# A change to a kernel

A Trainium2 kernel in Tile. Each change is traced through the code before it is run; then its result is given, and at the end why.

## The inputs

From the reference program:

~~~python
D_MODEL = 1024
BATCH = 1
SEQ = 2048
DEPTH = 1
CHUNK = 64
POOL_WIDTH = 1024
POOL_WINDOWS = (2, 4, 8, 16)
POOL_GROUPS = len(POOL_WINDOWS)
POOL_GROUP_WIDTH = POOL_WIDTH // POOL_GROUPS
HGRN_WIDTH = 1024
HGRN_EXPAND = 128
HGRN_HEADS = HGRN_WIDTH // HGRN_EXPAND
HGRN_HEAD_V = HGRN_WIDTH // HGRN_HEADS
MIX_WIDTH = POOL_WIDTH + HGRN_WIDTH
IN_WIDTH = 2 * POOL_WIDTH + 4 * HGRN_WIDTH
EPS = 1e-6
kernel_name = "hybrid_pool_hgrn2_adaln_block"
_drawn_inputs = setup_inputs
def setup_inputs(seed: int = 0) -> dict:
    key = jax.random.key(seed)
    ks = jax.random.split(key, 12)
    f32 = jnp.float32
    x = jax.random.normal(ks[0], (BATCH, SEQ, D_MODEL), f32)
    c = jax.random.normal(ks[1], (BATCH, D_MODEL), f32)
    norm_pre_w = 1.0 + 0.05 * jax.random.normal(ks[2], (DEPTH, D_MODEL), f32)
    ada_w = 0.5 * D_MODEL ** -0.5 * jax.random.normal(ks[3], (DEPTH, D_MODEL, 3 * D_MODEL), f32)
    ada_b = 0.01 * jax.random.normal(ks[4], (DEPTH, 3 * D_MODEL), f32)
    w_in = D_MODEL ** -0.5 * jax.random.normal(ks[5], (DEPTH, D_MODEL, IN_WIDTH), f32)
    pool_w = POOL_GROUP_WIDTH ** -0.5 * jax.random.normal(
        ks[6], (DEPTH, POOL_GROUPS, POOL_GROUP_WIDTH, POOL_GROUP_WIDTH), f32)
    pool_scale = 1.0 + 0.05 * jax.random.normal(ks[7], (DEPTH, POOL_WIDTH), f32)
    hgrn_lower_bounds = 0.5 * jax.random.normal(ks[8], (DEPTH, HGRN_WIDTH), f32)
    hgrn_norm_w = 1.0 + 0.05 * jax.random.normal(ks[9], (DEPTH, HGRN_HEAD_V), f32)
    w_out = MIX_WIDTH ** -0.5 * jax.random.normal(ks[10], (DEPTH, MIX_WIDTH, D_MODEL), f32)
    norm_post_w = 1.0 + 0.05 * jax.random.normal(ks[11], (DEPTH, D_MODEL), f32)
    return {"x": x, "c": c, "norm_pre_w": norm_pre_w, "ada_w": ada_w, "ada_b": ada_b,
            "w_in": w_in, "pool_w": pool_w, "pool_scale": pool_scale,
            "hgrn_lower_bounds": hgrn_lower_bounds, "hgrn_norm_w": hgrn_norm_w,
            "w_out": w_out, "norm_post_w": norm_post_w}
def setup_inputs(seed=0):
    import zlib
    import numpy as np
    out = dict(_drawn_inputs(seed))
    spreads = {}
    factors = {'ada_b': 4.513, 'pool_scale': 5.579, 'hgrn_norm_w': 4.362, 'norm_post_w': 3.601}
    for name, (base, spread) in spreads.items():
        noise = np.random.default_rng([zlib.crc32(name.encode()), seed]).standard_normal(out[name].shape)
        drawn = base * np.exp(spread * noise) if base else spread * noise
        out[name] = __import__('jax').numpy.asarray(drawn.astype(out[name].dtype))
    for name, factor in factors.items():
        out[name] = (out[name] * factor).astype(out[name].dtype)
    return out
~~~

## The kernel

This version passes the check below.

~~~python
from contextlib import nullcontext
import numpy as np
import concourse.bacc as bacc
import concourse.bass as bass
from concourse import mybir
from concourse.bass_utils import run_bass_kernel_spmd
from concourse.masks import make_identity
from concourse.tile import TileContext
F32 = mybir.dt.float32
F32R = mybir.dt.float32r
BF16 = mybir.dt.bfloat16
U8 = mybir.dt.uint8
AF = mybir.ActivationFunctionType
ALU = mybir.AluOpType
PSUM = bass.MemoryType.PSUM
DRAM = bass.MemoryType.DRAM
P = 128
D = 1024
KB = D // P
KH = KB // 2
T = 2048
DEPTH = 1
HALF = 1024
BLK = 512
C = 128
NC_ = BLK // C
HEADS = 8
WINDOWS = (2, 4, 8, 16)
GW = 256
EPS = 1e-6
U0, G0, Q0, F0, V0, H0 = 0, 1024, 2048, 3072, 4096, 5120
MB = 16
L_ = 16
def view(ap, offset, dims):
    return bass.AP(tensor=ap.tensor, offset=ap.offset + offset, ap=[ap.ap[0]] + [list(d) for d in dims])
def build(nc, tc, a):
    w_in = a["w_in"][0].rearrange("(k p) n -> p k n", p=P)
    w_out = a["w_out"][0].rearrange("(k p) n -> p k n", p=P)
    ada_w = a["ada_w"][0].rearrange("(p j) n -> p j n", j=KB)
    x = a["x"][0]
    out = a["out"][0]
    with tc.tile_pool(name="dram", bufs=1, space=DRAM) as dram, \
            tc.tile_pool(name="const", bufs=1) as cp, \
            tc.tile_pool(name="big", bufs=1) as big, \
            tc.tile_pool(name="psum", bufs=1, space=PSUM) as pp:
        wup = dram.tile([D, D], F32, name="wup")
        mix = dram.tile([T // P, P, MB, P], F32, name="mix")
        hsd = dram.tile([8, P, KH, BLK], F32, name="hsd")
        gnrow = dram.tile([1, D], F32, name="gnrow")
        def s_tile(name, shape=(P, 2, BLK), dt=F32R):
            return big.tile(list(shape), dt, name=name, tag="s", bufs=28)
        def w_tile(name):
            return big.tile([P, 2, BLK], F32R, name=name, tag="w", bufs=6)
        def raw_tile(name, shape, dt=F32):
            return big.tile(shape, dt, name=name, tag="raw", bufs=2)
        def bank(tag, shape=(P, BLK)):
            bufs = {"mm": 3, "lv": 2, "o": 1, "kv": 1, "tp": 1}[tag]
            return pp.tile(list(shape), F32, name="ps_" + tag, tag="ps_" + tag, bufs=bufs)
        ident = cp.tile([P, P], F32, name="ident")
        make_identity(nc, ident)
        ones_r = cp.tile([P, P], F32R, name="ones_r")
        ones = ones_r.bitcast(F32)
        nc.vector.memset(ones, 1.0)
        mhalf = cp.tile([P, 4], F32, name="mhalf")
        nc.vector.memset(mhalf, -0.5)
        rc = cp.tile([P, 4, 16], F32, name="rc")
        for g, w in enumerate(WINDOWS):
            for t in range(w - 1):
                nc.gpsimd.memset(rc[:, g, t:t + 1], float(np.float32(w) / np.float32(t + 1)))
        accs = []
        for i in range(2):
            t_ = cp.tile([P, NC_, C], F32, name=f"attn{i}")
            d_ = cp.tile([P, NC_, 32], F32, name=f"diag{i}")
            nc.gpsimd.memset(t_, 0.0)
            nc.gpsimd.memset(d_, 0.0)
            accs.append((t_, d_))
        state = [cp.tile([P, P], F32, name=f"state{h}") for h in range(HEADS)]
        halo = cp.tile([P, KB, L_], F32, name="halo")
        nc.gpsimd.memset(halo, 0.0)
        vec = cp.tile([P, 64], F32, name="vec")
        af = cp.tile([P, KB], F32, name="af")
        lb = cp.tile([P, KB], F32, name="lb")
        omlb = cp.tile([P, KB], F32, name="omlb")
        def rstd_of(ss, n, inv):
            nc.gpsimd.tensor_scalar(ss, ss, inv, EPS, ALU.mult, ALU.add)
            nc.gpsimd.tensor_tensor(ss, ss, mhalf[:, 0:n], ALU.pow)
        loads = []
        def load(dst, src):
            with tc.issue_after(loads[-1]) if loads else nullcontext():
                loads.append(nc.sync.dma_start(dst, src).ins)
        def modulate(eng, dst, src, k):
            if eng is nc.scalar:
                nc.scalar.activation(dst, src, AF.Identity, scale=af[:, k:k + 1], bias=sh[:, k:k + 1])
            else:
                eng.tensor_scalar(dst, src, af[:, k:k + 1], sh[:, k:k + 1], ALU.mult, ALU.add)
        def part(hi, lo, raw):
            nc.scalar.copy(hi, raw)
            nc.vector.tensor_tensor(lo, raw, hi.bitcast(F32), ALU.subtract)
        wsp_cm = tc.tile_pool(name="wsp", bufs=1)
        wsp = wsp_cm.__enter__()
        ws_cm = tc.tile_pool(name="ws", bufs=1)
        ws = ws_cm.__enter__()
        def short(name, tag, bufs=1, n=BLK, pool=None):
            return (pool or wsp).tile([P, n], F32, name=name, tag=tag, bufs=bufs)
        masks = {0: cp.tile([P, P], U8, name="mask0"), 1: cp.tile([P, 64], U8, name="mask1")}
        nc.vector.tensor_copy(masks[0], ident)
        nc.vector.tensor_copy(masks[1], ident.rearrange("p (n two) -> p n two", two=2)[:, :, 0])
        mt = wsp.tile([P, 64], F32, name="mt", tag="hx", bufs=1)
        for m in (2, 4, 8, 16):
            n = 64 // m
            mv = mt.rearrange("p (n m) -> p n m", m=m)
            nc.gpsimd.memset(mt, 1.0)
            nc.gpsimd.affine_select(out=mv, in_=mv, compare_op=ALU.is_ge, fill=0.0, base=0,
                                    pattern=[[-2 * m, n], [0, m]], channel_multiplier=1)
            nc.gpsimd.affine_select(out=mv, in_=mv, compare_op=ALU.is_ge, fill=0.0, base=m - 1,
                                    pattern=[[2 * m, n], [0, m]], channel_multiplier=-1)
            masks[m] = cp.tile([P, 16], U8, name=f"mask{m}")
            for q in range(4):
                qs = slice(q * 32, (q + 1) * 32)
                nc.vector.tensor_copy(masks[m][qs], mt[qs, q * 16:(q + 1) * 16])
        wup_v = wup.rearrange("(k p) n -> p k n", p=P)
        names = ("A11", "S1", "S2", "A12", "S3", "S4", "A22")
        S = {}
        stage = {(b, h): [s_tile("xn", dt=F32) for _ in range(2)] for b in range(2) for h in range(2)}
        stage[1, 1][1] = ws.tile([P, 2, BLK], F32, name="xn", tag="qk", bufs=3)
        def operand(raws):
            r = []
            for raw in raws:
                hi, lo = s_tile("hi"), s_tile("lo")
                for k in range(2):
                    part(hi[:, k], lo[:, k], raw[:, k])
                    r.append((hi[:, k], lo[:, k]))
            return r
        def fold_pool(g):
            raw = raw_tile("wraw", [P, KB, GW])
            load(raw, w_in[:, :, U0 + g * GW:U0 + (g + 1) * GW])
            pw = ws.tile([P, 2, GW], F32, name="pw", tag="f", bufs=2)
            load(pw, a["pool_w"][0, g].rearrange("(b p) n -> p b n", p=P))
            pwh = ws.tile([P, 2, GW], F32R, name="pwh", tag="v", bufs=2)
            pwl = ws.tile([P, 2, GW], F32R, name="pwl", tag="g", bufs=2)
            nc.gpsimd.tensor_copy(pwh, pw)
            nc.gpsimd.tensor_tensor(pwl, pw, pwh.bitcast(F32), ALU.subtract)
            wuT = {}
            wo = [s_tile("wo", (P, 4, GW), F32) for _ in range(2)]
            for k4 in range(0, KB, 4):
                for b in range(2):
                    ps = bank("lv")
                    for k in range(4):
                        nc.tensor.transpose(ps[:, k * P:(k + 1) * P], raw[:, k4 + k, b * P:(b + 1) * P], ident)
                    w = wuT[b, k4] = w_tile("wuT")
                    part(w[:, 0], w[:, 1], ps)
                for k2 in range(k4, k4 + 4, 2):
                    ps = bank("mm", (P, 2, GW))
                    for k in range(2):
                        ds = slice((k2 - k4 + k) * P, (k2 - k4 + k + 1) * P)
                        for b in range(2):
                            w = wuT[b, k4]
                            nc.tensor.matmul(ps[:, k], w[:, 0, ds], pwh[:, b], start=b == 0, stop=False)
                            nc.tensor.matmul(ps[:, k], w[:, 0, ds], pwl[:, b], start=False, stop=False)
                            nc.tensor.matmul(ps[:, k], w[:, 1, ds], pwh[:, b], start=False, stop=b == 1)
                    nc.scalar.copy(wo[k4 // 4][:, k2 - k4:k2 - k4 + 2], ps)
            def store():
                for k4 in range(2):
                    nc.sync.dma_start(wup_v[:, k4 * 4:k4 * 4 + 4, g * GW:(g + 1) * GW], wo[k4])
            return store
        ct = cp.tile([P, KB], F32, name="ct")
        load(ct, a["c"][0].rearrange("(p j) -> p j", j=KB))
        rows = wsp.tile([P, P], F32, name="rows", tag="w0", bufs=1)
        nc.vector.memset(rows, 0.0)
        nc.scalar.dma_start(rows[0:8], a["norm_pre_w"][0].rearrange("(k p) -> k p", p=P))
        nc.scalar.dma_start(rows[8:32], a["ada_b"][0].rearrange("(k p) -> k p", p=P))
        nc.scalar.dma_start(rows[32:40], a["hgrn_lower_bounds"][0].rearrange("(k p) -> k p", p=P))
        nc.scalar.dma_start(rows[40:48], a["pool_scale"][0].rearrange("(k p) -> k p", p=P))
        nc.scalar.dma_start(rows[48:49], a["hgrn_norm_w"])
        b0 = cp.tile([P, KB], F32, name="b0")
        mx = cp.tile([P, KB], F32, name="mx")
        sm = cp.tile([P, KB], F32, name="sm")
        vps = bank("tp", (P, P))
        nc.tensor.transpose(vps, rows, ident)
        nc.vector.tensor_copy(vec, vps[:, 0:64])
        nc.vector.tensor_copy(b0, vec[:, 32:40])
        nc.vector.tensor_copy(mx, b0)
        nc.vector.tensor_tensor(b0, b0, mx, ALU.subtract)
        nc.scalar.activation(b0, b0, AF.Exp)
        nc.vector.tensor_copy(sm, b0)
        nc.vector.reciprocal(sm, sm)
        nc.vector.tensor_tensor(sm, b0, sm, ALU.mult)
        nc.vector.tensor_tensor(lb, sm, sm, ALU.subtract)
        nc.vector.tensor_scalar(omlb, lb, -1.0, 1.0, ALU.mult, ALU.add)
        sc = cp.tile([P, KB], F32, name="sc")
        nc.scalar.activation(sc, ct, AF.Sigmoid)
        nc.vector.tensor_tensor(sc, sc, ct, ALU.mult)
        acc = [ws.tile([P, D], F32, name="acc", tag="qk", bufs=3) for _ in range(2)]
        def ada_part(half, j0):
            for j in range(j0, j0 + 2):
                t_ = s_tile("ada", (P, D), F32)
                load(t_, ada_w[:, j, half * D:(half + 1) * D])
                with tc.high_priority():
                    if j == 0:
                        nc.vector.tensor_scalar(acc[half], t_, sc[:, 0:1], None, ALU.mult)
                    else:
                        nc.vector.scalar_tensor_tensor(acc[half], t_, sc[:, j:j + 1], acc[half], ALU.mult, ALU.add)
        def first_x(s):
            xt = [s_tile("xt", (P, D), F32) for _ in range(2)]
            for i in range(2):
                load(xt[i], x[s * 256 + i * P:s * 256 + (i + 1) * P])
            with tc.high_priority():
                ss = wsp.tile([P, 2], F32, name="ss", tag="ss", bufs=4)
                for i in range(2):
                    junk = wsp.tile([P, D], BF16, name="junk", tag="wh", bufs=1)
                    nc.scalar.activation(junk, xt[i], AF.Square, accum_out=ss[:, i:i + 1])
                rstd_of(ss, 2, 1.0 / D)
                for i in range(2):
                    nc.vector.tensor_scalar(xt[i], xt[i], ss[:, i:i + 1], None, ALU.mult)
                for k in range(0, KB, 2):
                    ps = bank("kv" if k % 4 else "tp", (P, 2, 2 * P))
                    for kk in range(2):
                        for i in range(2):
                            nc.tensor.transpose(ps[:, kk, i * P:(i + 1) * P], xt[i][:, (k + kk) * P:(k + kk + 1) * P], ident)
                    nc.scalar.copy(stage[s // 2, k // KH][k % KH // 2][:, :, s % 2 * 256:(s % 2 + 1) * 256], ps)
        folded = [fold_pool(0), fold_pool(1)]
        ada_part(1, 0)
        ada_part(1, 2)
        folded.append(fold_pool(2))
        first_x(0)
        ada_part(1, 4)
        ada_part(1, 6)
        first_x(1)
        ada_part(0, 0)
        ada_part(0, 2)
        first_x(2)
        folded.append(fold_pool(3))
        first_x(3)
        ada_part(0, 4)
        ada_part(0, 6)
        mod = bank("o", (P, 2, KB))
        sh = cp.tile([P, KB], F32, name="sh")
        with tc.high_priority():
            for half in (1, 0):
                for k in range(KB):
                    nc.tensor.matmul(mod[:, half, k:k + 1], acc[half][:, k * P:(k + 1) * P], ones[:, 0:1],
                                     start=True, stop=True)
                if half:
                    nc.vector.tensor_tensor(af, mod[:, 1], vec[:, 16:24], ALU.add)
                    nc.vector.scalar_tensor_tensor(af, af, 1.0, vec[:, 0:8], ALU.add, ALU.mult)
                else:
                    nc.vector.tensor_tensor(sh, mod[:, 0], vec[:, 8:16], ALU.add)
        def granule(parts, ld=nc.sync.dma_start):
            raw = raw_tile("wraw", [P, KB, 2 * P])
            for i, (src, c0) in enumerate(parts):
                ld(raw[:, :, i * P:(i + 1) * P], src[:, :, c0:c0 + P])
            B11, B12 = raw[:, 0:KH, 0:P], raw[:, 0:KH, P:]
            B21, B22 = raw[:, KH:, 0:P], raw[:, KH:, P:]
            T1 = big.tile([P, KH, P], F32, name="T1", tag="tt", bufs=1)
            def put(src):
                w = w_tile("w")
                wv = w.rearrange("p s (k n) -> p s k n", n=P)
                part(wv[:, 0], wv[:, 1], src)
                return wv
            r = [put(B11)]
            nc.gpsimd.tensor_tensor(T1, B12, B11, ALU.subtract)
            r.append(put(T1))
            nc.gpsimd.tensor_tensor(B12, B22, B12, ALU.subtract)
            nc.gpsimd.tensor_tensor(B11, B22, T1, ALU.subtract)
            r.append(put(B11))
            r.append(put(B21))
            r.append(put(B12))
            r.append(put(B22))
            nc.gpsimd.tensor_tensor(B21, B21, B11, ALU.subtract)
            r.append(put(B21))
            return r
        def product(ps, w, s, start):
            for k in range(KH):
                for a_, b_ in ((0, 0), (0, 1), (1, 0)):
                    nc.tensor.matmul(ps, w[:, a_, k], s[k][b_], start=start and k == a_ == b_ == 0,
                                     stop=k == KH - 1 and a_ == 1, skip_group_check=not start)
        def quad(W, c12, c21, c22):
            X, Z, Y = bank("mm"), bank("mm"), bank("mm")
            product(X, W[0], S["A11"], True)
            with tc.high_priority():
                nc.scalar.copy(c21, X)
            product(Z, W[1], S["S1"], True)
            with tc.high_priority():
                nc.scalar.copy(c22, Z)
                nc.gpsimd.tensor_tensor(c22, c22, c21, ALU.add)
            product(Y, W[2], S["S2"], True)
            with tc.high_priority():
                nc.vector.tensor_tensor(c12, Y, c21, ALU.add)
            product(X, W[3], S["A12"], False)
            product(Y, W[4], S["S3"], False)
            with tc.high_priority():
                nc.vector.tensor_tensor(c22, Y, c22, ALU.add)
            product(Z, W[5], S["S4"], False)
            with tc.high_priority():
                nc.vector.tensor_tensor(c12, Z, c12, ALU.add)
            product(Y, W[6], S["A22"], False)
            with tc.high_priority():
                nc.vector.tensor_tensor(c21, Y, c21, ALU.add)
            return X
        def first_sums():
            engines = {(0, 0): (nc.vector, nc.scalar), (1, 0): (nc.scalar, nc.vector), (1, 1): (nc.vector, nc.gpsimd),
                       (0, 1): (nc.gpsimd, nc.scalar)}
            for q in ((0, 0), (1, 0), (1, 1), (0, 1)):
                for k in range(KH):
                    t_ = stage[q][k // 2][:, k % 2]
                    modulate(engines[q][k % 2], t_, t_, q[1] * KH + k)
                if q == (0, 0):
                    S["A11"] = operand(stage[q])
            A11, A12, A21, A22 = stage[0, 0], stage[0, 1], stage[1, 0], stage[1, 1]
            S1 = [s_tile("s1", dt=F32) for _ in range(2)]
            for j in range(2):
                for k in range(2):
                    nc.vector.tensor_tensor(S1[j][:, k], A21[j][:, k], A22[j][:, k], ALU.add)
                    nc.gpsimd.tensor_tensor(A21[j][:, k], A11[j][:, k], A21[j][:, k], ALU.subtract)
                    nc.vector.tensor_tensor(A11[j][:, k], S1[j][:, k], A11[j][:, k], ALU.subtract)
            S["S1"] = operand(S1)
            S["S2"] = operand(A11)
            S["A12"] = operand(A12)
            for j in range(2):
                for k in range(2):
                    nc.gpsimd.tensor_tensor(A12[j][:, k], A12[j][:, k], A11[j][:, k], ALU.subtract)
            S["S3"] = operand(A21)
            S["S4"] = operand(A12)
            S["A22"] = operand(A22)
        def second_sums(i):
            n = P // 2
            xt = wsp.tile([P, D], F32, name="x1", tag="x1", bufs=1)
            for b in range(2):
                t = HALF + b * BLK + i * n
                nc.sync.dma_start(xt[b * n:(b + 1) * n], x[t:t + n])
            ss = wsp.tile([P, 1], F32, name="ss1", tag="ss1", bufs=2)
            junk = wsp.tile([P, D], BF16, name="junk", tag="wh", bufs=1)
            nc.scalar.activation(junk, xt, AF.Square, accum_out=ss)
            rstd_of(ss, 1, 1.0 / D)
            nc.vector.tensor_scalar(xt, xt, ss, None, ALU.mult)
            for k in range(0, KH, 2):
                ps = bank("tp", (P, 4, P))
                hc = short("hc", "hx").rearrange("p (k j t) -> p k j t", k=2, t=n)
                hs = short("hs", "og", 3).rearrange("p (k j t) -> p k j t", k=2, t=n)
                for j in range(4):
                    kk = k + j // 2 + j % 2 * KH
                    nc.tensor.transpose(ps[:, j], xt[:, kk * P:(kk + 1) * P], ident)
                    to = hc[:, j // 2, j % 2 * 2:j % 2 * 2 + 2].rearrange("p b t -> p (b t)")
                    modulate(nc.scalar if j % 2 else nc.vector, to, ps[:, j], kk)
                A11, A21, A12, A22 = (hc[:, :, j] for j in range(4))
                S1, S2, S3, S4 = (hs[:, :, j] for j in range(4))
                nc.gpsimd.tensor_tensor(S1, A21, A22, ALU.add)
                nc.gpsimd.tensor_tensor(S2, S1, A11, ALU.subtract)
                nc.gpsimd.tensor_tensor(S3, A11, A21, ALU.subtract)
                nc.gpsimd.tensor_tensor(S4, A12, S2, ALU.subtract)
                for j, t_ in ((0, hc), (4, hs)):
                    for kk in range(2):
                        nc.sync.dma_start(hsd[j:j + 4, :, k + kk, i * n:(i + 1) * n].rearrange("j p t -> p j t"), t_[:, kk])
        def load_sums():
            of = {"A11": 0, "A12": 2, "A22": 3, "S1": 4, "S2": 5, "S3": 6, "S4": 7}
            for n in names:
                raws = [s_tile("sum", dt=F32), raw_tile("sum", [P, 2, BLK]) if n == names[-1] else s_tile("sum", dt=F32)]
                for j, raw in enumerate(raws):
                    nc.sync.dma_start(raw, hsd[of[n], :, 2 * j:2 * j + 2])
                S[n] = operand(raws)
        def gate_row():
            gn = wsp.tile([P, D], F32, name="gn", tag="x1", bufs=1)
            for j in range(KB):
                t_ = ws.tile([P, D], F32, name="adag", tag="qk", bufs=3)
                nc.sync.dma_start(t_, ada_w[:, j, 2 * D:3 * D])
                if j == 0:
                    nc.vector.tensor_scalar(gn, t_, sc[:, 0:1], None, ALU.mult)
                else:
                    nc.vector.scalar_tensor_tensor(gn, t_, sc[:, j:j + 1], gn, ALU.mult, ALU.add)
            r_ = [ws.tile([P, D], F32, name="rowb", tag="qk", bufs=3)[0:1] for _ in range(2)]
            nc.sync.dma_start(r_[0], a["ada_b"][:, 2 * D:3 * D])
            nc.sync.dma_start(r_[1], a["norm_post_w"])
            for n in range(2):
                ns = slice(n * BLK, (n + 1) * BLK)
                ps = bank("lv")
                nc.tensor.matmul(ps, ones, gn[:, ns], start=True, stop=True)
                nc.vector.tensor_tensor(r_[0][:, ns], ps[0:1], r_[0][:, ns], ALU.add)
            nc.vector.tensor_tensor(r_[0], r_[0], r_[1], ALU.mult)
            nc.sync.dma_start(gnrow, r_[0])
        def store_mix(kb, t0, src):
            j = t0 // P
            nc.sync.dma_start(mix[j:j + NC_, :, kb].rearrange("j p t -> p j t"), src.rearrange("p (j t) -> p j t", t=P))
        def pool_block(kb, t0, ue, last_ue, gate, pre):
            g = kb // 2
            win = WINDOWS[g]
            L = win - 1
            nc.gpsimd.tensor_copy(ue[:, 0:L_], last_ue)
            s_ = short("s_", "w0", n=L_ + BLK)
            sg = short("sg", "og", 3)
            nc.scalar.activation(sg, gate, AF.Sigmoid)
            nc.vector.tensor_tensor(sg, gate, sg, ALU.mult)
            nc.vector.tensor_tensor(s_[:, 2:], ue[:, 2:], ue[:, 1:-1], ALU.add)
            d = 2
            while d < win:
                s2 = short("s2", "wh", n=L_ + BLK)
                lo_ = 2 * d
                nc.vector.tensor_tensor(s2[:, lo_:], s_[:, lo_:], s_[:, lo_ - d:-d], ALU.add)
                s_, d = s2, 2 * d
                if d < win:
                    s3 = short("s3", "w0", n=L_ + BLK)
                    lo_ = 2 * d
                    nc.vector.tensor_tensor(s3[:, lo_:], s_[:, lo_:], s_[:, lo_ - d:-d], ALU.add)
                    s_, d = s3, 2 * d
            if t0 == 0:
                nc.vector.tensor_tensor(s_[:, L_:L_ + L], s_[:, L_:L_ + L], rc[:, g, 0:L], ALU.mult)
            dd = s_[:, L_:]
            nc.vector.scalar_tensor_tensor(dd, dd, 1.0 / win, ue[:, L_:], ALU.mult, ALU.subtract)
            nc.vector.tensor_tensor(sg, sg, dd, ALU.mult)
            store_mix(kb, t0, sg)
        def pool_step(kb, base, W):
            ue = [short("ue", "vc", 2, L_ + BLK) for _ in range(2)]
            gx = short("gx", "hx")
            X = quad(W, ue[0][:, L_:], gx, ue[1][:, L_:])
            pool_block(kb, base, ue[0], halo[:, kb], X, None)
            pool_block(kb, base + BLK, ue[1], ue[0][:, BLK:], gx, None)
            nc.gpsimd.tensor_copy(halo[:, kb], ue[1][:, BLK:])
        def halves(t_, tag):
            n = t_.shape[1]
            wh = wsp.tile([P, n], F32R, name="wh", tag=tag, bufs=1)
            wl = wsp.tile([P, n], F32R, name="wl", tag="og", bufs=3)
            part(wh, wl, t_)
            return wh, wl
        def fq_step(hd, W):
            qk = [ws.tile([P, 2, BLK], F32, name="qk", tag="qk", bufs=3) for _ in range(2)]
            fs = [short("f", "f", 2, pool=ws) for _ in range(2)]
            X = quad(W, qk[0][:, 0], fs[1], qk[1][:, 0])
            nc.scalar.activation(fs[0], X, AF.Sigmoid)
            nc.scalar.activation(fs[1], fs[1], AF.Sigmoid)
            r = []
            for b in range(2):
                f, Q, K = fs[b], qk[b][:, 0], qk[b][:, 1]
                nc.scalar.activation(f, f, AF.Identity, scale=omlb[:, hd:hd + 1], bias=lb[:, hd:hd + 1])
                nc.vector.tensor_scalar(K, f, -1.0, 1.0, ALU.mult, ALU.add)
                tcn = short("tcn", "tcn", 2, pool=ws)
                td = ws.tile([P, NC_], F32, name="td", tag="td", bufs=4)
                tm = {1: f}
                o, src, n = 0, f, BLK
                while n > NC_:
                    sv = src.rearrange("p (n two) -> p n two", two=2)
                    n //= 2
                    dst = tcn[:, o:o + n] if n > NC_ else td
                    nc.gpsimd.tensor_tensor(dst, sv[:, :, 0], sv[:, :, 1], ALU.mult)
                    tm[BLK // n] = dst
                    src, o = dst, o + n
                r.append((qk[b], tm))
            return r
        def attn_unit(hd, b, qk, tm):
            attn, diag = accs[b]
            Q, K = qk[:, 0], qk[:, 1]
            f = tm[1]
            w0 = short("w0", "w0")
            nc.vector.tensor_tensor(w0, Q, K, ALU.mult)
            prods = [halves(w0, "wh")]
            nc.vector.tensor_tensor(Q, Q, f, ALU.mult)
            Qp, Kp = (t_.rearrange("p (n two) -> p n two", two=2) for t_ in (Q, K))
            w1 = short("w1", "w1", n=BLK // 2)
            nc.gpsimd.tensor_tensor(w1, Qp[:, :, 1], Kp[:, :, 0], ALU.mult)
            prods.append(halves(w1, "w1h"))
            def place(m, data):
                n = 16 // m
                dst = view(diag[:, 0, :], m, [(32, NC_), (2 * m, n), (1, m)])
                mk = view(masks[m][:, :], 0, [(0, NC_), (m, n), (1, m)])
                nc.vector.copy_predicated(dst, mk, view(data, 0, [(16, NC_), (m, n), (1, m)]))
            def update(m):
                n = BLK // (2 * m)
                tv = tm[m]
                if m == 1:
                    dst = view(Q, 1, [(BLK - 1, 2), (2, n)])
                    t_ = view(tv[:, 0:1], 0, [(1, 2), (2, n)])
                else:
                    dst = view(Q, m, [(BLK - m, 2), (2 * m, n), (1, m)])
                    t_ = view(tv[:, 0:1], 0, [(1, 2), (2, n), (0, m)])
                nc.vector.tensor_tensor(dst, dst, t_, ALU.mult)
            update(1)
            for m in (2, 4, 8, 16):
                ps = bank("lv", (P, NC_ * 16))
                for c in range(NC_):
                    for q in range(4):
                        t = c * C + q * 32
                        nc.tensor.matmul(ps[q * 32:(q + 1) * 32, c * 16:(c + 1) * 16], K[:, t:t + 32],
                                         view(Q, t + m, [(2 * m, 16 // m), (1, m)]), start=True, stop=True)
                place(m, ps)
                update(m)
            for q in range(4):
                eng = nc.vector.tensor_copy if q % 2 else nc.scalar.copy
                qs = slice(q * 32, (q + 1) * 32)
                eng(attn[qs, :, qs], diag[qs])
            for (wh, wl), m in zip(prods, (0, 1)):
                n = wh.shape[1]
                ps = bank("lv", (P, NC_, n // NC_))
                pf = ps.rearrange("p c t -> p (c t)")
                nc.tensor.matmul(pf, ones_r, wh, start=True, stop=False)
                nc.tensor.matmul(pf, ones_r, wl, start=False, stop=True)
                dst = attn if m == 0 else view(attn[:, 0, :], 1, [(C, NC_), (2, 64)])
                nc.vector.copy_predicated(dst, view(masks[m][:, :], 0, [(0, NC_), (1, n // NC_)]), ps)
            ps = bank("lv", (P, NC_, 32))
            for c in range(NC_):
                for q in (0, 2):
                    t = c * C + q * 32
                    nc.tensor.matmul(ps[q * 32:(q + 1) * 32, c], K[:, t:t + 32], Q[:, t + 32:t + 64],
                                     start=True, stop=True)
            for q in (0, 2):
                eng = nc.vector.tensor_copy if q else nc.scalar.copy
                qs = slice(q * 32, (q + 1) * 32)
                eng(attn[qs, :, (q + 1) * 32:(q + 2) * 32], ps[qs])
            update(32)
            ps = bank("lv", (P, NC_, 64))
            for c in range(NC_):
                t = c * C
                nc.tensor.matmul(ps[0:64, c], K[:, t:t + 64], Q[:, t + 64:t + 128], start=True, stop=True)
            nc.scalar.copy(attn[0:64, :, 64:128], ps[0:64])
            update(64)
            ps = bank("tp", (P, NC_, P))
            for c in range(NC_):
                nc.tensor.transpose(ps[:, c], K[:, c * C:(c + 1) * C], ident)
            kd = ws.tile([P, NC_, P], F32, name="kd", tag="kd", bufs=2)
            nc.scalar.copy(kd, ps)
            return attn, Q, kd, tm[C]
        def hv_step(W):
            vc = [short("vc", "vc", 2, L_ + BLK) for _ in range(2)]
            gx = short("gx", "hx")
            X = quad(W, vc[0][:, 0:BLK], gx, vc[1][:, 0:BLK])
            r = []
            for b in range(2):
                pre = gx if b else X
                g = short("g", "g", 2, pool=ws)
                nc.scalar.activation(g, pre, AF.Sigmoid)
                nc.vector.tensor_tensor(g, pre, g, ALU.mult)
                ps = bank("tp", (P, NC_, P))
                for c in range(NC_):
                    nc.tensor.transpose(ps[:, c], vc[b][:, c * C:(c + 1) * C], ident)
                v = ws.tile([P, NC_, P], F32, name="v", tag="v", bufs=2)
                nc.scalar.copy(v, ps)
                r.append((v, g))
            return r
        def out_unit(hd, t0, attn, Q, kd, td, v, g):
            first = t0 == 0
            kv = bank("kv", (P, NC_, P))
            for c in range(NC_):
                nc.tensor.matmul(kv[:, c], kd[:, c], v[:, c], start=True, stop=True)
            sx = ws.tile([P, NC_ - 1, P], F32, name="sx", tag="sx", bufs=1)
            st = state[hd]
            ops = bank("o", (P, NC_, P))
            for c in range(NC_):
                s_in = st if c == 0 else sx[:, c - 1]
                s_out = st if c == NC_ - 1 else sx[:, c]
                zero = first and c == 0
                nc.tensor.matmul(ops[:, c], attn[:, c], v[:, c], start=True, stop=zero)
                if not zero:
                    nc.tensor.matmul(ops[:, c], Q[:, c * C:(c + 1) * C], s_in, start=False, stop=True)
                    nc.vector.scalar_tensor_tensor(s_out, s_in, td[:, c:c + 1], kv[:, c], ALU.mult, ALU.add)
                else:
                    nc.vector.tensor_copy(s_out, kv[:, c])
            og = short("og", "og", 3).rearrange("p (c v) -> p c v", v=P)
            ss = ws.tile([P, NC_], F32, name="ss", tag="ss", bufs=4)
            for c in range(NC_):
                nc.scalar.activation(og[:, c], ops[:, c], AF.Square, accum_out=ss[:, c:c + 1])
            rstd_of(ss, NC_, 1.0 / P)
            nc.vector.tensor_tensor(og, ops, view(ss, 0, [(1, NC_), (0, P)]), ALU.mult)
            ps = bank("tp", (P, NC_, P))
            for c in range(NC_):
                nc.tensor.transpose(ps[:, c], og[:, c], ident)
            nc.vector.tensor_tensor(g, ps.rearrange("p c t -> p (c t)"), g, ALU.mult)
            store_mix(KB + hd, t0, g)
        w_res = {}
        def load_w_out(i):
            raw = raw_tile("woraw", [P, 2, D])
            nc.sync.dma_start(raw, w_out[:, 2 * i:2 * i + 2])
            for j in range(2):
                k = 2 * i + j
                s = vec[:, 40 + k:41 + k] if k < KB else vec[:, 48:49]
                for n in range(2):
                    ns = slice(n * BLK, (n + 1) * BLK)
                    w = s_tile("wout") if i < 7 else w_tile("wout")
                    nc.scalar.activation(w[:, 0], raw[:, j, ns], AF.Copy, scale=s)
                    nc.vector.scalar_tensor_tensor(w[:, 1], raw[:, j, ns], s, w[:, 0].bitcast(F32), ALU.mult, ALU.subtract)
                    w_res[k, n] = w[:, 0], w[:, 1]
        fin = []
        mixes = []
        gnb = []
        def load_mix(t):
            mp = fin[0].tile([P, MB, P], F32, name="mp", tag="mp", bufs=1)
            nc.sync.dma_start(mp, mix[t])
            hi = fin[0].tile([P, MB, P], F32R, name="mix_hi", tag="hi", bufs=2)
            lo = fin[0].tile([P, MB, P], F32R, name="mix_lo", tag="lo", bufs=1)
            for k in range(0, MB, 8):
                part(hi[:, k:k + 8], lo[:, k:k + 8], mp[:, k:k + 8])
            return hi, lo
        steps = []
        for half in range(2):
            for hd in range(HEADS):
                steps.append((half, "fq", hd))
                steps.append((half, "hv", hd))
                if half == 0 and hd >= 1:
                    steps.append((half, "pool", hd - 1))
                if half == 1 and hd >= 2:
                    steps.append((half, "pool", hd - 2))
            steps += [(half, "pool", KB - 1)] if half == 0 else [(half, "pool", KB - 2), (half, "pool", KB - 1)]
        def columns(step):
            half, what, n = step
            if what == "fq":
                return (w_in, F0 + n * P), (w_in, Q0 + n * P)
            if what == "hv":
                return (w_in, H0 + n * P), (w_in, V0 + n * P)
            return (w_in, G0 + n * P), (wup_v, n * P)
        W = granule(columns(steps[0]), load)
        with tc.issue_after(loads[-1]):
            for store in folded:
                store()
        with tc.high_priority():
            first_sums()
        pending = []
        for i, step in enumerate(steps):
            half, what, n = step
            base = half * HALF
            if i and steps[i - 1][0] != half:
                load_sums()
            nxt = granule(columns(steps[i + 1])) if i + 1 < len(steps) else None
            if what == "fq":
                fq = fq_step(n, W)
                pending = [attn_unit(n, b, *fq[b]) for b in range(2)]
            elif what == "hv":
                vg = hv_step(W)
                for b in range(2):
                    out_unit(n, base + b * BLK, *pending[b], *vg[b])
            else:
                pool_step(n, base, W)
            if half == 0 and what != "fq" and 2 <= n < 6:
                second_sums(2 * (n - 2) + (what == "pool"))
            if half == 0 and what == "pool" and n == 6:
                gate_row()
            W = nxt
            if half == 1 and what == "hv" and n == HEADS - 1:
                ws_cm.__exit__(None, None, None)
                fin_cm = tc.tile_pool(name="fin", bufs=1)
                fin.append(fin_cm.__enter__())
        mixes.append(load_mix(0))
        for i in range(MB // 2):
            load_w_out(i)
        mixes.append(load_mix(1))
        gn = w_tile("gnb").bitcast(F32).rearrange("p s n -> p (s n)")
        nc.sync.dma_start(gn, gnrow[0].partition_broadcast(P))
        for t in range(T // P):
            ts = slice(t * P, (t + 1) * P)
            final = t == T // P - 1
            xt = wsp.tile([P, D], F32, name="xf", tag="x1", bufs=1)
            nc.sync.dma_start(xt, x[ts])
            hi, lo = mixes.pop(0)
            yb = [bank("mm"), bank("lv")]
            todo = [(k, a_, s, n) for k in range(MB) for a_, s in ((hi, 0), (hi, 1), (lo, 0)) for n in range(2)]
            if final:
                todo.sort(key=lambda q_: q_[3])
            for k, a_, s, n in todo:
                nc.tensor.matmul(yb[n], a_[:, k], w_res[k, n][s],
                                 start=k == 0 and a_ is hi and s == 0, stop=k == MB - 1 and a_ is lo)
            if t + 2 < T // P:
                mixes.append(load_mix(t + 2))
            ss = wsp.tile([P, 2], F32, name="ssy", tag="ss", bufs=4)
            ot = big.tile([P, D], F32, name="ot", tag="raw", bufs=2)
            for n in range(2):
                ns = slice(n * BLK, (n + 1) * BLK)
                nc.scalar.activation(ot[:, ns], yb[n], AF.Square, accum_out=ss[:, n:n + 1])
            nc.vector.tensor_tensor(ss[:, 0:1], ss[:, 0:1], ss[:, 1:2], ALU.add)
            rstd_of(ss[:, 0:1], 1, 1.0 / D)
            for n in range(2):
                ns = slice(n * BLK, (n + 1) * BLK)
                nc.vector.scalar_tensor_tensor(ot[:, ns], yb[n], ss[:, 0:1], gn[:, ns], ALU.mult, ALU.mult)
                nc.vector.tensor_tensor(ot[:, ns], ot[:, ns], xt[:, ns], ALU.add)
                if final:
                    nc.sync.dma_start(out[ts, ns], ot[:, ns])
            if not final:
                nc.sync.dma_start(out[ts], ot)
        fin_cm.__exit__(None, None, None)
        wsp_cm.__exit__(None, None, None)
def kernel(x, c, norm_pre_w, ada_w, ada_b, w_in, pool_w, pool_scale,
           hgrn_lower_bounds, hgrn_norm_w, w_out, norm_post_w):
    arrays = dict(x=x, c=c, norm_pre_w=norm_pre_w, ada_w=ada_w, ada_b=ada_b, w_in=w_in, pool_w=pool_w,
                  pool_scale=pool_scale, hgrn_lower_bounds=hgrn_lower_bounds, hgrn_norm_w=hgrn_norm_w,
                  w_out=w_out, norm_post_w=norm_post_w)
    arrays = {k: np.ascontiguousarray(np.asarray(v)) for k, v in arrays.items()}
    nc = bacc.Bacc("TRN2", target_bir_lowering=False, num_devices=1, dynamic_dma_scratch_size=1024)
    a = {k: nc.dram_tensor(k, v.shape, mybir.dt.from_np(v.dtype), kind="ExternalInput").ap()
         for k, v in arrays.items()}
    a["out"] = nc.dram_tensor("out_0_dram", arrays["x"].shape, F32, kind="ExternalOutput").ap()
    with TileContext(nc, schedule_with_timeline_sim=True) as tc:
        build(nc, tc, a)
    r = run_bass_kernel_spmd(nc, [arrays], core_ids=[0])
    return r.results[0]["out_0_dram"]
~~~

## The check

Each version is built for the chip and then run in the instruction-level simulator with its race detector on. The run must end, and the outputs must be finite and agree with the reference within bounds. A version can fail by a data race, a semaphore race, a deadlock, NaN or inf, wrong values, a read of memory that it has not written, or a refusal by the build. The simulator fills memory that was never written with NaN and refuses most reads of bytes that still belong to an earlier tile. Tile gives a tile its slot at its first write; tiles of one tag take their slots in the order in which the code first writes them, while other ready work may be reordered; a deadlock over slots is found when the kernel is built. The race detector takes semaphore waits and drains, with what follows from them, as order. Queue order serves between TensorE's matmuls and transposes, except in the row-tile case below; on another engine it does not order a compute instruction's write after an earlier compute instruction's read, whatever the distance. It also counts as data races, when nothing orders them, two engines on one PSUM bank and 32-partition quadrant, reads included; two matmuls from different row tiles of one tiling mode into one bank and quadrant; and two Pool instructions in which different Q7 cores both read or both write the same 16 partitions, the cores being counted from each operand's start partition. A wait on an engine's compute instruction covers its earlier compute instructions. Most reads of SBUF or PSUM bytes last written under another tensor's name are refused, padding included.

## Change 1, to the kernel above

~~~diff
--- before.py
+++ after.py
@@ -105,7 +105,7 @@
         masks = {0: cp.tile([P, P], U8, name="mask0"), 1: cp.tile([P, 64], U8, name="mask1")}
         nc.vector.tensor_copy(masks[0], ident)
         nc.vector.tensor_copy(masks[1], ident.rearrange("p (n two) -> p n two", two=2)[:, :, 0])
-        mt = wsp.tile([P, 64], F32, name="mt", tag="hx", bufs=1)
+        mt = wsp.tile([P, 64], F32, name="mt", tag="hx", bufs=2)
         for m in (2, 4, 8, 16):
             n = 64 // m
             mv = mt.rearrange("p (n m) -> p n m", m=m)
@@ -333,24 +333,26 @@
             nc.scalar.activation(junk, xt, AF.Square, accum_out=ss)
             rstd_of(ss, 1, 1.0 / D)
             nc.vector.tensor_scalar(xt, xt, ss, None, ALU.mult)
-            for k in range(0, KH, 2):
-                ps = bank("tp", (P, 4, P))
-                hc = short("hc", "hx").rearrange("p (k j t) -> p k j t", k=2, t=n)
-                hs = short("hs", "og", 3).rearrange("p (k j t) -> p k j t", k=2, t=n)
-                for j in range(4):
-                    kk = k + j // 2 + j % 2 * KH
-                    nc.tensor.transpose(ps[:, j], xt[:, kk * P:(kk + 1) * P], ident)
-                    to = hc[:, j // 2, j % 2 * 2:j % 2 * 2 + 2].rearrange("p b t -> p (b t)")
-                    modulate(nc.scalar if j % 2 else nc.vector, to, ps[:, j], kk)
-                A11, A21, A12, A22 = (hc[:, :, j] for j in range(4))
-                S1, S2, S3, S4 = (hs[:, :, j] for j in range(4))
-                nc.gpsimd.tensor_tensor(S1, A21, A22, ALU.add)
-                nc.gpsimd.tensor_tensor(S2, S1, A11, ALU.subtract)
-                nc.gpsimd.tensor_tensor(S3, A11, A21, ALU.subtract)
-                nc.gpsimd.tensor_tensor(S4, A12, S2, ALU.subtract)
-                for j, t_ in ((0, hc), (4, hs)):
-                    for kk in range(2):
-                        nc.sync.dma_start(hsd[j:j + 4, :, k + kk, i * n:(i + 1) * n].rearrange("j p t -> p j t"), t_[:, kk])
+            for k4 in range(0, KH, 2):
+                ps = bank("tp", (P, 2, 2, P))
+                for k in range(2):
+                    for j in range(2):
+                        kk = k4 + k + j * KH
+                        nc.tensor.transpose(ps[:, k, j], xt[:, kk * P:(kk + 1) * P], ident)
+                for k in range(2):
+                    hc = short("hc", "hc", n=2 * P).rearrange("p (j t) -> p j t", t=n)
+                    hs = short("hs", "hs", n=2 * P).rearrange("p (j t) -> p j t", t=n)
+                    for j in range(2):
+                        to = hc[:, 2 * j:2 * j + 2].rearrange("p b t -> p (b t)")
+                        modulate(nc.scalar if j else nc.vector, to, ps[:, k, j], k4 + k + j * KH)
+                    A11, A21, A12, A22 = (hc[:, j] for j in range(4))
+                    S1, S2, S3, S4 = (hs[:, j] for j in range(4))
+                    nc.gpsimd.tensor_tensor(S1, A21, A22, ALU.add)
+                    nc.gpsimd.tensor_tensor(S2, S1, A11, ALU.subtract)
+                    nc.gpsimd.tensor_tensor(S3, A11, A21, ALU.subtract)
+                    nc.gpsimd.tensor_tensor(S4, A12, S2, ALU.subtract)
+                    for j, t_ in ((0, hc), (4, hs)):
+                        nc.sync.dma_start(hsd[j:j + 4, :, k4 + k, i * n:(i + 1) * n].rearrange("j p t -> p j t"), t_)
         def load_sums():
             of = {"A11": 0, "A12": 2, "A22": 3, "S1": 4, "S2": 5, "S3": 6, "S4": 7}
             for n in names:
@@ -409,7 +411,7 @@
             store_mix(kb, t0, sg)
         def pool_step(kb, base, W):
             ue = [short("ue", "vc", 2, L_ + BLK) for _ in range(2)]
-            gx = short("gx", "hx")
+            gx = short("gx", "hx", 2)
             X = quad(W, ue[0][:, L_:], gx, ue[1][:, L_:])
             pool_block(kb, base, ue[0], halo[:, kb], X, None)
             pool_block(kb, base + BLK, ue[1], ue[0][:, BLK:], gx, None)
@@ -453,7 +455,7 @@
             prods = [halves(w0, "wh")]
             nc.vector.tensor_tensor(Q, Q, f, ALU.mult)
             Qp, Kp = (t_.rearrange("p (n two) -> p n two", two=2) for t_ in (Q, K))
-            w1 = short("w1", "w1", n=BLK // 2)
+            w1 = short("w1", "w0", n=BLK // 2)
             nc.gpsimd.tensor_tensor(w1, Qp[:, :, 1], Kp[:, :, 0], ALU.mult)
             prods.append(halves(w1, "w1h"))
             def place(m, data):
@@ -513,12 +515,12 @@
             ps = bank("tp", (P, NC_, P))
             for c in range(NC_):
                 nc.tensor.transpose(ps[:, c], K[:, c * C:(c + 1) * C], ident)
-            kd = ws.tile([P, NC_, P], F32, name="kd", tag="kd", bufs=2)
+            kd = ws.tile([P, NC_, P], F32, name="kd", tag="kd", bufs=1)
             nc.scalar.copy(kd, ps)
             return attn, Q, kd, tm[C]
         def hv_step(W):
             vc = [short("vc", "vc", 2, L_ + BLK) for _ in range(2)]
-            gx = short("gx", "hx")
+            gx = short("gx", "hx", 2)
             X = quad(W, vc[0][:, 0:BLK], gx, vc[1][:, 0:BLK])
             r = []
             for b in range(2):
@@ -579,12 +581,12 @@
         mixes = []
         gnb = []
         def load_mix(t):
-            mp = fin[0].tile([P, MB, P], F32, name="mp", tag="mp", bufs=1)
-            nc.sync.dma_start(mp, mix[t])
             hi = fin[0].tile([P, MB, P], F32R, name="mix_hi", tag="hi", bufs=2)
             lo = fin[0].tile([P, MB, P], F32R, name="mix_lo", tag="lo", bufs=1)
             for k in range(0, MB, 8):
-                part(hi[:, k:k + 8], lo[:, k:k + 8], mp[:, k:k + 8])
+                mp = fin[0].tile([P, 8, P], F32, name="mp", tag="mp", bufs=1)
+                nc.sync.dma_start(mp, mix[t][:, k:k + 8])
+                part(hi[:, k:k + 8], lo[:, k:k + 8], mp)
             return hi, lo
         steps = []
         for half in range(2):
~~~

### Trace

1. Hunks in order.
- `mt`: tag "hx" in `wsp` goes from 1 to 2 slots.
- `second_sums`: PSUM tile "tp" becomes (P,2,2,P); `hc` and `hs` move from tags "hx"/"og" to new tags "hc"/"hs", 256 fp32 each, 1 slot, one pair per k; DMAs to `hsd` go per k.
- `pool_step`: `gx` on "hx" with 2 slots.
- `attn_unit`: `w1` moves from tag "w1" to tag "w0" (1 slot, shared with `w0`).
- `kd`: tag "kd" in `ws` goes from 2 slots to 1.
- `hv_step`: `gx` on "hx" with 2 slots.
- `load_mix`: `mp` becomes (P,8,P), loaded twice per call, 1 slot.

2. Tag "hx". Its users after the change are `mt` and the two `gx` tiles, all with bufs=2; `hc` has left. The counts agree. A second slot only removes waits. `gx` is written by `nc.scalar.copy(c21, X)` before any read.

3. `second_sums` indices. KH=4, so k4 = 0, 2. For k4=0: `ps[:,0,0]` is block 0, `ps[:,0,1]` block 4, `ps[:,1,0]` block 1, `ps[:,1,1]` block 5. For k4=2: blocks 2, 6, 3, 7. The old code had kk = k + j//2 + j%2*KH, the same four blocks. `ps` holds 512 fp32, one bank. `hc` is (P,4,64); `to` for j=0 covers slots 0:2 (A11, A21: low feature block, tokens of b=0 and b=1), for j=1 slots 2:4 (A12, A22). The `modulate` index `k4 + k + j * KH` equals the transposed block. All 256 columns of `hc` are written before the GpSimd reads, and S1..S4 fill `hs`. The DMA destination `hsd[j:j+4, :, k4+k, i*64:(i+1)*64]` rearranged is (P,4,64), equal to `t_`. k4+k runs 0..3 and i runs 0..7, so `hsd` is covered. With one slot, the second `hc` waits for the DMA out of the first, which depends only on earlier work. Values and waits are sound.

4. `w1` on tag "w0". Readers of `w0`: `halves(w0, "wh")`, that is `nc.scalar.copy(hi, raw)` and the VectorE subtract. `w1` is first written by `nc.gpsimd.tensor_tensor(w1, Qp[:, :, 1], Kp[:, :, 0], ALU.mult)` and needs `w0` released. Does that release need anything after `w1`? It needs the "wh" slot and an "og" slot, both freed by earlier units. All of this stands earlier in program order, so no cycle forms here. The slot is sized to the largest tile (`s_`, 528 fp32), and `w1` has 256.

5. `kd` with one slot. The driver has `pending = [attn_unit(n, b, *fq[b]) for b in range(2)]`, so two `kd` tiles are made in the "fq" step. The only reader is `nc.tensor.matmul(kv[:, c], kd[:, c], v[:, c], ...)` in `out_unit`, in the following "hv" step. For hd=0, call them kd0 (b=0) and kd1 (b=1). `nc.scalar.copy(kd, ps)` for kd1 needs the slot of kd0, which frees only after the four `kv` matmuls of `out_unit` b=0. Those come later in program order. Tile may reorder ready work, so the question is whether those matmuls can run without the copy into kd1.

6. What the `kv` matmuls need: kd0 (written) and `v` of b=0. That `v` is written in `hv_step` by `nc.scalar.copy(v, ps)`, with `ps = bank("tp", (P, NC_, P))` filled by `nc.tensor.transpose(ps[:, c], vc[b][:, c * C:(c + 1) * C], ident)`. The table in `bank` gives `"tp": 1`, a single slot. The tiles of "ps_tp" in code order around this point:
- tpA: `attn_unit` b=0, K transposes, read by the copy into kd0.
- tpB: `attn_unit` b=1, K transposes, read by the copy into kd1.
- tpC: `hv_step` b=0, vc transposes, read by the copy into `v` (b=0).
- tpD: `hv_step` b=1.
Tiles of one tag are first written in code order, so tpB takes the slot before tpC. tpB releases only after its reader, the copy into kd1, has run.

7. The chain, followed link by link:
- the copy into kd1 waits for the release of kd0;
- kd0 releases after the `kv` matmuls of `out_unit` b=0;
- those matmuls read `v` of b=0;
- that `v` is copied from tpC;
- tpC waits for the single "tp" slot, held by tpB;
- tpB releases after the copy into kd1.
The chain closes on itself. Could tpC be written before tpB? The tag order forbids it. Does `v` have another source? `r.append((v, g))` passes only the tile filled from tpC. With bufs=2 the copy into kd1 had a free slot, tpB released, and the first link did not exist. The cycle appears at the first pair of steps, (0,"fq",0) and (0,"hv",0), and on every schedule.

8. `load_mix`. For k=0 and k=8, `mp` is (P,8,128) fp32, loaded from `mix[t][:, k:k + 8]` with the same shape, and read whole by `part`. The second `mp` waits for the ScalarE copy and the VectorE subtract on the first. Those need the "hi" and "lo" slots, as before. `load_mix(1)` needs the single "lo" slot, held until the t=0 matmuls, which need `w_res` and not this load. The `gn` and `xt` loads are independent work that Tile may place ahead. No cycle is forced by these lines.

9. Space per partition. `wsp`: "hx" +2048 B, "hc" +1024 B, "hs" +1024 B, "w1" −1024 B, net +3072 B. `ws`: "kd" −2048 B. Net +1024 B while `ws` is open. `fin`: "mp" −4096 B, so −1024 B net in the last phase. A rough total while `ws` is open, in KiB:
- `big`: s 112, w 24, raw 16, tt 2, sum 154.
- `ws`: qk 12, f 4, v 4, g 4, tcn 4, kd 2, sx 1.5, small tags about 0.3, about 31.8.
- `wsp`: hx 4, w0 2.06, wh 2.06, og 6, vc 4.13, x1 4, w1h 1, hc 1, hs 1, small about 0.2, about 25.5.
- `cp`: ident and ones 1, attn 4, diag 1, state 4, halo 0.5, the rest about 1.4, about 11.9.

The sum is about 223 KiB. The Trainium skill, in "SBUF — State Buffer", gives 224 KiB active per partition, and the kernel sets `dynamic_dma_scratch_size=1024`, leaving about 223 KiB = 228352 B. In bytes, without padding: big 157696; ws 32256+128 = 32384; wsp 4096+2112+2112+6144+4224+4096+1024·3+40 = 25896; cp 1024+4096+1024+4096+512+256+256+16+256 (masks)+8·32 = 11792. The total is 227768 B, 584 B under the limit. Padding of the small tiles may use up that margin, so a space refusal is possible but not shown.

10. Weighing. The slot cycle between "kd" and "ps_tp" in step 7 is certain on every schedule and is met at the first head. The space overflow of step 9 is only possible, as it rests on padding that these lines do not fix. The other hunks close. The forecast is a deadlock over slots, found when the kernel is built.

Verdict before the run: it deadlocks (chance of passing: 3 in 100).

### Result

The version deadlocked.

~~~text
DeadlockException: Deadlock detected!
Tile x1_3812 (needed by I-3813, InstDMACopy from kernel.py::330) is waiting for a slot of tag 'x1' (without tag= or offset=, a tile's tag is its name) of pool 'wsp' (bufs=1); all of that tag's slots are held by x1_2985.
Tile ps_tp_1509 (needed by I-1510, InstMatmult from kernel.py::533) is waiting for a slot of tag 'ps_tp' (without tag= or offset=, a tile's tag is its name) of pool 'psum' (bufs=1); all of that tag's slots are held by ps_tp_1373.
Tile kd_1378 (needed by I-1379, InstTensorCopy from kernel.py::519) is waiting for a slot of tag 'kd' (without tag= or offset=, a tile's tag is its name) of pool 'ws' (bufs=1); all of that tag's slots are held by kd_1250.
Tile wraw_2217 (needed by I-2218, InstDMACopy from kernel.py::251) is waiting for a slot of tag 'raw' of pool 'big' (bufs=2); all of that tag's slots are held by wraw_1595, wraw_2002.
Tile qk_1624 (needed by I-1670, InstTensorTensor from kernel.py::288) is waiting for a slot of tag 'qk' (without tag= or offset=, a tile's tag is its name) of pool 'ws' (bufs=3); all of that tag's slots are held by qk_1002, qk_1003, qk_1625.
Tile ps_mm_2035 (needed by I-2050, InstMatmult from kernel.py::275) is waiting for a slot of tag 'ps_mm' (without tag= or offset=, a tile's tag is its name) of pool 'psum' (bufs=3); all of that tag's slots are held by ps_mm_1629, ps_mm_1630, ps_mm_2034.
Tile w_1621 (needed by I-1622, InstTensorCopy from kernel.py::97) is waiting for a slot of tag 'w' (without tag= or offset=, a tile's tag is its name) of pool 'big' (bufs=6); all of that tag's slots are held by w_1399, w_1406, w_1603, w_1608, w_1614, w_1617.
Tile g_2128 (needed by I-2129, InstActivation from kernel.py::529) is waiting for a slot of tag 'g' (without tag= or offset=, a tile's tag is its name) of pool 'ws' (bufs=2); all of that tag's slots are held by g_1506, g_1516.
If the tiles on a line above must be live at the same time, raise bufs= for their tag or give some of them another tag.
[cut]
~~~

## Trying a fix

Steps 5 to 7 found it. The message ties `kd_1378`, the b=1 copy waiting on `kd_1250`, to `ps_tp_1509`, the `hv_step` transposes waiting on `ps_tp_1373`. A repair must cut one link. Moving the `hv_step` transposes to the "kv" bank does that and keeps the single `kd` slot.

~~~diff
--- before.py
+++ after.py
@@ -529,5 +529,5 @@
                 nc.scalar.activation(g, pre, AF.Sigmoid)
                 nc.vector.tensor_tensor(g, pre, g, ALU.mult)
-                ps = bank("tp", (P, NC_, P))
+                ps = bank("kv", (P, NC_, P))
                 for c in range(NC_):
                     nc.tensor.transpose(ps[:, c], vc[b][:, c * C:(c + 1) * C], ident)
~~~

Both `v` tiles now fill through "ps_kv" without waiting for `kd`. The b=0 `kv` matmuls then free `kd`, the b=1 copy frees "ps_tp", and the `og` transposes follow. PSUM stays at eight banks. The remaining risk is SBUF: restoring a second `kd` would add 2048 B, which this avoids. With small tiles padded to 32 B, the total is about 228160 B against about 228352 B, so an unseen small reservation could still overflow it. Chance of passing: 76 in 100.

The patched version passed the check.

The pass confirms that moving the `hv_step` transposes off "tp" cures the fault: the waits no longer close, with one `kd` slot and every hunk of the change kept. The patched version was not run on a chip. The `v` transposes now share the single "kv" bank with the `kv` matmuls. The pass also settles that SBUF fits, though not the byte totals. No hunk was tested alone.

## Why change 1 failed

The deciding rule is Tile's: a slot is given at first write, and tiles of one tag are first written in code order. Before the change, `bufs=2` protected these lines: one "fq" step makes two `kd` tiles, and both could be written before `out_unit` read either. With one slot, no input of the first reader may wait for the second copy.

On a chip. The build stops while the instructions are being ordered, so no program exists and nothing reaches a chip.

The trace in hindsight. Step 7 decided it, on the "tp" order of step 6; both hold.

Step 9 is right in "256 (masks)": the masks take 128+64+4·16 = 256 B. It is false in "8·32", which counts eight small tiles where `af`, `lb`, `omlb`, `ct`, `b0`, `mx`, `sm`, `sc`, `sh` are nine, 288 B. So `cp` is 11824 B, the total without padding 227800 B, the margin 552 B, not "584 B". Its rough "the rest about 1.4" KiB for `cp` is too high: `rc`, `vec`, `mhalf`, the masks and the nine small tiles take 1072 B, about 1.05 KiB.

Step 9 took 228352 B as the limit and left padding open. The patched version keeps the same SBUF tags, tile shapes and slot counts and was built, so space was not the fault; its pass also agrees with steps 2, 3, 4 and 8.

To carry over. When `bufs` of a tag is lowered, count the tiles of that tag that the code writes before the last use of the first one. If they exceed the new count, follow the inputs of the uses that must end before its release back through every other tag whose slots can all be held, PSUM tags included, in code order, to see whether the chain returns to the blocked write.
